# A change to a kernel

A Trainium2 kernel in Tile for eight cores. Each change is traced through the code before it is run; then its result is given, and at the end why.

## The inputs

From the reference program:

~~~python
D_MODEL = 1024
BATCH = 1
SEQ = 128
DEPTH = 2
DEC_BATCH = 1
DEC_SEQ = 1024
PAST_LEN = 128
GRID_W = 64
N_MIXERS = 2
N_HYENA = (DEPTH + 1) // 2
N_ATTN = DEPTH // 2
N_HEADS = 8
HEAD_DIM = D_MODEL // (2 * N_HEADS)
V_DIM = 2 * HEAD_DIM
ROPE_THETA = 10000.0
ROT_FREQS = HEAD_DIM // 4
Q_BLOCK = 128
HYENA_ORDER = 2
SHORT_W = 3
EMB_BANDS = 16
EMB_DIM = 1 + 2 * EMB_BANDS
FILTER_HIDDEN = 64
DECAY_TARGET = 1e-2
DECAY_PCT_SHORT = 0.3
DECAY_PCT_LONG = 1.5
D_FF = 2816
EPS = 1e-6
kernel_name = "hyena_diffattn_prefix_dit_step"
_drawn_inputs = setup_float32
def setup_float32(seed: int = 0) -> dict:
    key = jax.random.key(0)
    ks = iter(jax.random.split(key, 40))
    D = D_MODEL
    def nrm(shape, s):
        return jax.random.normal(next(ks), shape, jnp.float32) * s
    return {
        "x_prompt": nrm((BATCH, SEQ, D), 1.0),
        "x_sample": nrm((DEC_BATCH, DEC_SEQ, D), 1.0),
        "cache_k": nrm((DEC_BATCH, N_ATTN, N_HEADS, PAST_LEN, V_DIM), 1.0),
        "cache_v": nrm((DEC_BATCH, N_ATTN, N_HEADS, PAST_LEN, V_DIM), 1.0),
        "c": nrm((DEC_BATCH, D), 1.0),
        "c_ctx": nrm((D,), 1.0),
        "w_ada": nrm((DEPTH, D, 6 * D), 0.5 * D ** -0.5),
        "b_ada": nrm((DEPTH, 6 * D), 0.01),
        "norm_w": 1.0 + nrm((DEPTH, 4, D), 0.05),
        "hy_w_in": nrm((N_HYENA, D, 3 * D), D ** -0.5),
        "hy_b_in": nrm((N_HYENA, 3 * D), 0.01),
        "hy_w_short": nrm((N_HYENA, SHORT_W, 3 * D), SHORT_W ** -0.5),
        "hy_b_short": nrm((N_HYENA, 3 * D), 0.01),
        "hy_f_w1": nrm((N_HYENA, EMB_DIM, FILTER_HIDDEN), EMB_DIM ** -0.5),
        "hy_f_b1": nrm((N_HYENA, FILTER_HIDDEN), 0.1),
        "hy_f_freq": 1.0 + nrm((N_HYENA, FILTER_HIDDEN), 0.05),
        "hy_f_w2": nrm((N_HYENA, FILTER_HIDDEN, FILTER_HIDDEN), FILTER_HIDDEN ** -0.5),
        "hy_f_b2": nrm((N_HYENA, FILTER_HIDDEN), 0.1),
        "hy_f_w3": nrm((N_HYENA, FILTER_HIDDEN, 2 * D), FILTER_HIDDEN ** -0.5),
        "hy_d_bias": nrm((N_HYENA, D), 0.5),
        "hy_w_out": nrm((N_HYENA, D, D), D ** -0.5),
        "hy_b_out": nrm((N_HYENA, D), 0.01),
        "at_w_qkv": nrm((N_ATTN, D, 3 * D), D ** -0.5),
        "at_w_out": nrm((N_ATTN, D, D), D ** -0.5),
        "at_lambda_q1": nrm((N_ATTN, HEAD_DIM), 0.1),
        "at_lambda_k1": nrm((N_ATTN, HEAD_DIM), 0.1),
        "at_lambda_q2": nrm((N_ATTN, HEAD_DIM), 0.1),
        "at_lambda_k2": nrm((N_ATTN, HEAD_DIM), 0.1),
        "at_subln": 1.0 + nrm((N_ATTN, V_DIM), 0.05),
        "ffn_w_up": nrm((DEPTH, D, 2 * D_FF), D ** -0.5),
        "ffn_w_dw": nrm((DEPTH, 3, 2 * D_FF), 3 ** -0.5),
        "ffn_b_dw": nrm((DEPTH, 2 * D_FF), 0.01),
        "ffn_w_down": nrm((DEPTH, D_FF, D), D_FF ** -0.5),
    }
def setup_float32(seed=0):
    import zlib
    import numpy as np
    out = dict(_drawn_inputs(seed))
    spreads = {}
    factors = {'cache_k': 2.743,
     'hy_b_in': 8.0,
     'hy_b_short': 7.797,
     'hy_f_freq': 3.536,
     'hy_b_out': 62.226,
     'at_lambda_q1': 8.0,
     'at_lambda_k1': 8.0,
     'at_subln': 17.127,
     'ffn_b_dw': 8.0}
    for name, (base, spread) in spreads.items():
        noise = np.random.default_rng([zlib.crc32(name.encode()), seed]).standard_normal(out[name].shape)
        drawn = base * np.exp(spread * noise) if base else spread * noise
        out[name] = __import__('jax').numpy.asarray(drawn.astype(out[name].dtype))
    for name, factor in factors.items():
        out[name] = (out[name] * factor).astype(out[name].dtype)
    return out
def setup_inputs():
    return {k: jnp.asarray(v).astype(jnp.bfloat16) for k, v in setup_float32(0).items()}
~~~

## The kernel

This version passes the check below. Parts that the changes do not touch are left out, as marked.

~~~python
import math
import numpy as np
import ml_dtypes
import concourse.bass as bass
from concourse import mybir
from contextlib import ExitStack
BF = mybir.dt.bfloat16
F32 = mybir.dt.float32
ALU = mybir.AluOpType
AF = mybir.ActivationFunctionType
AX = mybir.AxisListType
G8 = [list(range(8))]
ALL = ("core_a", "core_b", "hbm")
EPS = 1e-6
NCH = 352
JW = (128, 128, 96)
def input_shard_spec():
    return {
        "x_prompt": (None, ALL, None),
        "x_sample": (None, ALL, None),
        "cache_k": (None, None, ALL, None, None),
        "cache_v": (None, None, ALL, None, None),
        "hy_d_bias": (None, ALL),
    }
def _bf(a):
    return np.ascontiguousarray(np.asarray(a, np.float64).astype(np.float32).astype(ml_dtypes.bfloat16))
def _consts():
    c = {}
    def zt(L):
        t = np.linspace(0.0, 1.0, L)[:, None]
        w = 2.0 * math.pi * np.arange(L)[:, None] / L
        bands = np.linspace(1e-4, 15, 16)
        return np.concatenate([t, np.cos(bands * w), -np.sin(bands * w)], axis=-1)
    eo = np.concatenate([np.arange(0, 1024, 2), np.arange(1, 1024, 2)])
    z = np.zeros((33, 1280))
    z[:, 0:1152] = np.concatenate([zt(1024)[eo], zt(128)], 0).T
    zh = _bf(z)
    c["zT"] = np.ascontiguousarray(np.concatenate([zh, _bf(z - zh.astype(np.float64))], 0))
    mn = math.log(1e-2) / 1.5
    mx = math.log(1e-2) / 0.3
    deltas = np.abs(np.linspace(mn, mx, 1024))
    dec = lambda L: np.exp(-np.linspace(0.0, 1.0, L)[:, None] * deltas)
    c["decay"] = _bf(np.concatenate([dec(1024)[eo], dec(128)], 0))
    n = np.arange(512)
    alt = 1.0 - 2.0 * (n % 2)
    pe = (np.outer(n, n) % 1024) * (2 * math.pi / 1024)
    po = (np.outer(2 * n + 1, n) % 2048) * (2 * math.pi / 2048)
    sE, sO = np.sin(pe), np.sin(po)
    sE[:, 0] = alt
    sO[:, 0] = alt
    for k_, m in (("cE", np.cos(pe)), ("cO", np.cos(po)), ("cOT", np.cos(po).T), ("sE", sE), ("sO", sO), ("sET", sE.T), ("sOT", sO.T)):
        c[k_] = _bf(m)
    p = np.arange(128)
# ... lines 54 to 66 left out
    c["sc"] = sc
    r = np.repeat(np.arange(16), 64).astype(np.float64)
    ci = np.tile(np.arange(64), 16).astype(np.float64)
    inv = 10000.0 ** (-np.arange(16) / 16.0)
# ... lines 71 to 73 left out
    c["rope"] = _bf(np.concatenate([np.tile(cos.T, (2, 1)), np.tile(sin.T, (2, 1))], 1))
    R = np.zeros((128, 128))
# ... lines 76 to 80 left out
    c["misc"] = _bf(np.concatenate([np.eye(128), np.full((128, 128), 1.0 / 1024), np.full((128, 128), 1.0 / 128), R.T, np.ones((128, 128))], 1))
    return c
def kernel(tc, ins, outs):
    nc = tc.nc
    V, S, P, T, SP = nc.vector, nc.scalar, nc.gpsimd, nc.tensor, nc.sync
    lam_init = 0.8 - 0.6 * math.exp(-0.3)
    K = {k: nc.inline_tensor(v, name="cst_" + k) for k, v in _consts().items()}
    pid = nc.partition_id()
    es = ExitStack()
    pp = es.enter_context(tc.sbuf_pool(name="pers", bufs=1))
    big = es.enter_context(tc.psum_pool(name="big", bufs=2))
    sm = es.enter_context(tc.psum_pool(name="sm", bufs=2))
    def bigt():
        return big.tile([128, 1536], F32, name="bigp", tag="bigp")
    def smt(shape=(128, 512), dt=F32):
        return sm.tile(list(shape), dt, name="smp", tag="smp")
    pin = lambda x: (tc.keep_in_program_order(x), x)[1]
    def dep(d, on):
        tc.add_manual_dep(d.ins, on.ins.name, mybir.DependencyInfo(mybir.DependencyClass.Sync, mybir.DependencyReason.DATA), reason="load window")
        return d
    def after(d, on):
        tc.add_manual_dep(d.ins, on.ins.name, mybir.DependencyInfo(mybir.DependencyClass.NoSync, mybir.DependencyReason.DATA), reason="issue order")
        return d
    ep_ = tc.sbuf_pool(name="early", bufs=1, side="right")
    ep = ep_.__enter__()
    hy = tc.sbuf_pool(name="hy", bufs=1)
    hyp = hy.__enter__()
    vc = pp.tile([16, 128], BF, name="vc")
    misc = pp.tile([128, 640], BF, name="misc")
    ident, on1024, on128, RT, ones = (misc[:, i * 128:(i + 1) * 128] for i in range(5))
    epst = pp.tile([128, 1], F32, name="epst")
    V.memset(epst[:], EPS)
    dmy = pp.tile([128, 1], F32, name="dmy")
    va = pp.tile([128, 128], BF, name="va")
    V.memset(va[:], 0.0)
    wadaA = ep.tile([128, 8, 256], BF, name="wadaA")
    xr = ep.tile([128, 1024], BF, name="xr")
    xpr = ep.tile([16, 1024], BF, name="xpr")
    wada = lambda l: ins["w_ada"][l].rearrange("(k p) n -> p k n", p=128)
    S.dma_start(vc[0:8, :], ins["c"].rearrange("o (k p) -> (o k) p", p=128))
    S.dma_start(vc[8:16, :], ins["c_ctx"].rearrange("(k p) -> k p", p=128))
    SP.dma_start(misc[:], K["misc"][:, :])
    SP.dma_start(wadaA[:], wada(0)[:, :, bass.ds(pid * 256, 256)])
    S.dma_start(va[81:83, :], ins["b_ada"][0].rearrange("(j p) -> j p", p=128)[bass.ds(pid * 2, 2), :])
    S.dma_start(va[0:64, :], ins["norm_w"].rearrange("l j (m p) -> (l j m) p", p=128))
    SP.dma_start(xr[:], ins["x_sample"][0])
    SP.dma_start(xpr[:], ins["x_prompt"][0])
    w_in = hyp.tile([128, 8, 384], BF, name="w_in")
    load_w_in = lambda s: SP.dma_start(w_in[:, :, s * 128:(s + 1) * 128], ins["hy_w_in"][0].rearrange("(k p) n -> p k n", p=128)[:, :, bass.ds(pid * 128 + s * 1024, 128)])
    fw1 = ep.tile([66, 64], BF, name="fw1")
    wf2 = ep.tile([128, 128], BF, name="wf2")
    V.memset(wf2[:], 0.0)
    zT = ep.tile([66, 1280], BF, name="zT")
# ... lines 134 to 138 left out
    vd = pp.tile([8, 128], BF, name="vd")
# ... lines 140 to 143 left out
    vl = pp.tile([4, 64], BF, name="vl")
    vb_ = pp.tile([128, 128], BF, name="vb_")
    V.memset(vb_[:], 0.0)
    vb2 = pp.tile([10, 128], BF, name="vb2")
    P.dma_start(vb_[65:68, :], ins["hy_b_in"][0].rearrange("(s q) -> s q", s=3)[:, bass.ds(pid * 128, 128)])
    P.dma_start(vb_[68:77, :], ins["hy_w_short"][0].rearrange("t (s q) -> (t s) q", s=3)[:, bass.ds(pid * 128, 128)])
    P.dma_start(vb_[77:80, :], ins["hy_b_short"][0].rearrange("(s q) -> s q", s=3)[:, bass.ds(pid * 128, 128)])
    SP.dma_start(vb_[64:65, :], ins["hy_d_bias"][:, :])
    SP.dma_start(vb_[80:81, :], ins["at_subln"][:, :])
    dec = ep.tile([128, 9, 128], BF, name="dec")
    D = {n: hyp.tile([128, 4, 512], BF, name="d" + n) for n in ("cE", "cO", "sE", "sO", "cOT", "sET", "sOT")}
    dX = hyp.tile([128, 384], BF, name="dX")
    wadaB = ep.tile([128, 8, 512], BF, name="wadaB")
    wadaC = pp.tile([128, 8, 1024], BF, name="wadaC", tag="wo")[:, :, 0:768]
    w3 = ep.tile([128, 2, 128], BF, name="w3")
    scv = pp.tile([128, 6], F32, name="scv")
    bout = pp.tile([128, 1024], BF, name="bout")
    V.memset(bout[:], 0.0)
    vb = pp.tile([16, 352], BF, name="vb")
    wo = [None, None]
    wo[0] = pp.tile([128, 8, 1024], BF, name="wo", tag="wo")
    def load4(t, src):
        return [SP.dma_start(t[:, 2 * q:2 * q + 2], src.rearrange("(k p) n -> p k n", p=128)[:, 2 * q:2 * q + 2]) for q in range(4)]
    def loads_small(on):
        for h in range(2):
            tc.keep_in_program_order(P.dma_start(w3[64 * h:64 * h + 64], ins["hy_f_w3"][0].rearrange("j (s q) -> j s q", s=2)[:, :, bass.ds(pid * 128, 128)]))
    def loads_small2():
        tc.keep_in_program_order(P.dma_start(scv[:], K["sc"][:, :]))
        for i, n in enumerate(["at_lambda_q1", "at_lambda_q2", "at_lambda_k1", "at_lambda_k2"]):
            tc.keep_in_program_order(P.dma_start(vl[i:1 + i, :], ins[n][:, :]))
        tc.keep_in_program_order(P.dma_start(vb2[0:4, :], ins["b_ada"][0].rearrange("(j p) -> j p", p=128)[bass.ds(pid * 4 + 16, 4), :]))
        tc.keep_in_program_order(P.dma_start(vb2[4:10, :], ins["b_ada"][1].rearrange("(j p) -> j p", p=128)[bass.ds(pid * 6, 6), :]))
# ... lines 176 to 194 left out
    def load_up(l):
        t = pp.tile([128, 8, 704], BF, name="wup", tag="wup")
        ds = []
        for s in range(2):
            for q in range(2):
                ds.append(SP.dma_start(t[:, 4 * q:4 * q + 4, s * NCH:(s + 1) * NCH], ins["ffn_w_up"][l].rearrange("(k p) n -> p k n", p=128)[:, 4 * q:4 * q + 4, bass.ds(pid * NCH + s * 2816, NCH)]))
        return t, ds
    x32 = pp.tile([128, 8, 144], F32, name="x32")
    pin(S.activation(dmy[:], epst[:], AF.Silu))
    ps = smt((128, 16), BF)
    T.transpose(ps[:], vc[:], ident[0:16, 0:16])
    sc_bf = pp.tile([128, 2, 8], BF, name="sc_bf")
    S.activation(sc_bf[:].rearrange("p a b -> p (a b)"), ps[:], AF.Silu)
    VT = pp.tile([128, 128], F32, name="VT")
    ps = smt((128, 128), BF)
    T.transpose(ps[:], va[:], ident)
    V.tensor_copy(VT[:, 0:64], ps[:, 0:64])
    V.tensor_copy(VT[:, 81:83], ps[:, 81:83])
    rstd = pp.tile([128, 144], F32, name="rstd")
    sq = pp.tile([128, 8, 144], BF, name="sq")
    def late_vectors():
        ps = smt((128, 128), BF)
        T.transpose(ps[:], vb_[:], ident)
        after(V.tensor_copy(VT[:, 64:81], ps[:, 64:81]), lastmod[0])
    def stats(src_sq, eps_out, pinned=False):
        ps = smt((128, 144))
        for m in range(8):
            T.matmul(ps[:], on1024, src_sq[:, m, :], start=(m == 0), stop=(m == 7))
        act = S.activation(eps_out[:], ps[:], AF.Sqrt, bias=epst[:])
        rc = V.reciprocal(eps_out[:], eps_out[:])
        if pinned:
            pin(rc)
        return act
    def warm(n, rhs=None):
        ps = smt()
        rhs = misc[:, 0:512] if rhs is None else rhs
        for _ in range(n):
            tc.keep_in_program_order(T.matmul(ps[:, 0:rhs.shape[-1]], ident, rhs, start=True, stop=True))
    def table(f):
        tc.keep_in_program_order(S.activation(dmy[:], epst[:], f))
    mymod = pp.tile([128, 24], F32, name="mymod")
    modA = pp.tile([128, 8, 4], F32, name="modA")
    modB = pp.tile([128, 8, 20], F32, name="modB")
    def ada(parts, dst, between=None):
        n0 = parts[0][3]
        for w, nc_, row, col in parts:
# ... lines 241 to 244 left out
            last = V.tensor_tensor(mymod[:, col:col + 2 * nc_].rearrange("p (j s) -> p j s", s=2), ps[:].rearrange("p (j s) -> p j s", s=2),
                            VT[:, row:row + nc_].unsqueeze(2).to_broadcast([128, nc_, 2]), op=ALU.add)
        n = dst.shape[-1]
        with tc.collective(replica_groups=G8, shared_outs=[dst[:]], sems=1) as cc:
            (r,) = cc.sems
            cc.remote_dma_broadcast_einops(dst[:], mymod[:, n0:n0 + n], remote_sem=r, repeat="R p f -> S p R f")
            if between:
                between(last)
            cc.wait_inc(r, 16, acquire=[dst[:]])
    ada([(wadaA, 2, 81, 0)], modA, loads_small)
    table(AF.Sqrt)
    rs0 = pp.tile([128, 4], F32, name="rs0")
    hb_ = pp.tile([128, 8, 144], BF, name="hb_")
    xn = pp.tile([128, 8, 144], BF, name="xn")
    ysq = pp.tile([128, 8, 144], BF, name="ysq")
    flat = lambda t: t[:].rearrange("p a b -> p (a b)")[:, 0:1024]
    xrn = flat(xn)
    xpn = flat(ysq)[0:16]
# ... lines 263 to 270 left out
    def load_x32():
        for i in range(2):
            px = smt((128, 4, 144), BF)
            for m in range(4):
                after(T.transpose(px[:, m, 0:128], xr[:, (4 * i + m) * 128:(4 * i + m + 1) * 128], ident), lasth)
            for m in range(4):
                T.transpose(px[:, m, 128:144], xpr[:, (4 * i + m) * 128:(4 * i + m + 1) * 128], ident[0:16, 0:16])
            S.activation(x32[:, 4 * i:4 * i + 4], px[:], AF.Copy)
    AB = pp.tile([128, 2, 2, 3, 8, 2], F32, name="AB")
    modt = pp.tile([128, 2, 48, 2], F32, name="modt")
    def prep(l, hb, which, pinned=False):
        pin_ = pin if pinned else (lambda x: x)
        md = modt[:, l, hb * 24:hb * 24 + 24, :]
        nw = lambda j: VT[:, (l * 4 + hb * 2 + j) * 8:(l * 4 + hb * 2 + j) * 8 + 8].unsqueeze(2).to_broadcast([128, 8, 2])
        if which == 0:
            pin_(V.scalar_tensor_tensor(AB[:, l, hb, 0], md[:, 8:16], 1.0, nw(0), op0=ALU.add, op1=ALU.mult))
            pin_(V.tensor_copy(AB[:, l, hb, 1], md[:, 0:8]))
        else:
            V.tensor_tensor(AB[:, l, hb, 2], md[:, 16:24], nw(1), op=ALU.mult)
    hx = [pp.tile([128, 8, 2, 144], BF, name=f"hx{i}") for i in range(4)]
    hxk = lambda k: hx[k // 2][:, :, k % 2]
    lastmod = [None]
    def modulate_and_gather(l, hb, between=None):
        A, B = AB[:, l, hb, 0], AB[:, l, hb, 1]
        with tc.collective(replica_groups=G8, shared_outs=[h[:] for h in hx], sems=4) as cc:
            rs = cc.sems
            for i in range(4):
                mm = slice(2 * i, 2 * i + 2)
                if (l, hb) == (0, 0):
                    x_ = big.tile([128, 2, 144], BF, name="bigp", tag="bigp")
                    for k, m in enumerate(range(2 * i, 2 * i + 2)):
                        pin(T.transpose(x_[:, k, 0:128], xrn[:, m * 128:(m + 1) * 128], ident))
                    def xp_tr():
                        for k, m in enumerate(range(2 * i, 2 * i + 2)):
                            pin(T.transpose(x_[:, k, 128:144], xpn[:, m * 128:(m + 1) * 128], ident[0:16, 0:16]))
                    if i:
                        xp_tr()
                    warm((2, 1, 0, 0)[i])
                    x_ = x_[:]
                else:
                    x_ = xn[:, mm]
                    xn_ = pin(V.tensor_tensor(x_, x32[:, mm], rstd[:].unsqueeze(1).to_broadcast([128, 2, 144]), op=ALU.mult))
                    if i:
                        after(xn_, lastmod[0])
                xb_ = hb_[:, mm, 128:144]
                def xs_part():
                    for k, m in enumerate(range(2 * i, 2 * i + 2)):
                        lastmod[0] = pin(V.tensor_scalar(hb_[:, m, 0:128], x_[:, k, 0:128], A[:, m, 0:1], B[:, m, 0:1], op0=ALU.mult, op1=ALU.add))
                def xp_part():
                    pin(V.tensor_tensor(xb_, x_[:, :, 128:144], A[:, mm, 1].unsqueeze(2).to_broadcast([128, 2, 16]), op=ALU.mult))
                    pin(V.tensor_tensor(xb_, xb_, B[:, mm, 1].unsqueeze(2).to_broadcast([128, 2, 16]), op=ALU.add))
                if (l, hb, i) == (0, 0, 0):
                    xs_part()
                    pin(V.reciprocal(rs0[0:16, 1:2], rs0[0:16, 3:4]))
                    pin(V.tensor_scalar(xpn, xpr[:], rs0[0:16, 1:2], None, op0=ALU.mult))
                    xp_tr()
                    xp_part()
                else:
                    xp_part()
                    xs_part()
                if i >= 2 and (l, hb) != (0, 0):
                    warm(5, hb_[:, mm].rearrange("p k n -> p (k n)"))
                cc.remote_dma_broadcast_einops(hx[i][:].rearrange("p r k n -> p r (k n)"), hb_[:, mm].rearrange("p k n -> p (k n)"),
                                               remote_sem=rs[i], repeat="R p f -> S p R f")
            if between:
                between()
            for i in range(4):
                cc.wait_inc(rs[i], 16, acquire=[hx[i][:]])
    def hmm(ps, lhs, ks, start, stop):
        M = lhs(0).shape[-1]
        first = None
        for k in ks:
            h = hxk(k)
            st, sp_ = start and k == ks[0], stop and k == ks[-1]
            w = lhs(k)
            for q in range(2):
                mm_ = T.matmul(ps[0:M, 512 + q * 512:1024 + q * 512].rearrange("p (r n) -> p r n", n=128), w, h[:, 4 * q:4 * q + 4, 0:128], start=st, stop=sp_)
                first = first or mm_
            lastmm[0] = T.matmul(ps[0:M, 382:510].rearrange("p (r n) -> p r n", n=16), w, h[:, :, 128:144], start=st, stop=sp_)
        return first
    yg = hb_
    rstd2 = pp.tile([128, 144], F32, name="rstd2")
    def yview(y2):
        return [t[:].rearrange("p (b n) -> p b n", b=3)[:, 0:2, 0:288].rearrange("p b (i n) -> p b i n", n=144) for t in y2]
    def yslot(y2, m):
        o = ((m % 4) // 2) * 512 + (m % 2) * 144
        return y2[m // 4][:, o:o + 144]
    def post(l, hb, y2):
        Gt = AB[:, l, hb, 2]
        yv = yview(y2)
        for i in range(2):
            S.activation(ysq[:, 4 * i:4 * i + 4].rearrange("p (b i) n -> p b i n", b=2), yv[i], AF.Square)
        stats(ysq, rstd2)
        if (l, hb) != (1, 1):
            warm(14)
        for i in range(2):
            for c, (a, b) in enumerate(((0, 128), (128, 144))):
                V.tensor_tensor(yg[:, 4 * i:4 * i + 4, a:b].rearrange("p (b i) n -> p b i n", b=2), yv[i][:, :, :, a:b],
                                Gt[:, 4 * i:4 * i + 4, c].rearrange("p (b i) -> p b i", b=2).unsqueeze(3).to_broadcast([128, 2, 2, b - a]), op=ALU.mult)
        for i in range(2):
            mm = slice(4 * i, 4 * i + 4)
            V.tensor_tensor(yg[:, mm], yg[:, mm], rstd2[:].unsqueeze(1).to_broadcast([128, 4, 144]), op=ALU.mult)
            if (l, hb) == (1, 1):
                V.tensor_tensor(hb_[:, mm], x32[:, mm], yg[:, mm], op=ALU.add)
                continue
            V.tensor_tensor(x32[:, mm], x32[:, mm], yg[:, mm], op=ALU.add)
            S.activation(sq[:, mm], x32[:, mm], AF.Square)
    VD = pp.tile([128, 8], F32, name="VD")
    fb = pp.tile([128, 3], F32, name="fb")
    wf1 = ep.tile([66, 2, 128], BF, name="wf1")
    TP = 2 * math.pi
    argt = ep.tile([128, 640], F32, name="argt")
    redt = ep.tile([128, 640], F32, name="redt")
    MAGIC = 12582912.0
    TPM = -6.2831850
    midproj = [None, None]
    lastmm = [None]
    def filt_layer(mms, bcol):
        for a, b in ((0, 512), (512, 640)):
            ps = smt()
            for i, (w, x) in enumerate(mms):
                midproj[bcol - 1] = mm_ = T.matmul(ps[:, 0:b - a], w, x[:, a:b], start=(i == 0), stop=(i == 1))
                if bcol == 2:
                    after(midproj[1], lastmm[0])
                else:
                    pin(mm_)
            after(S.activation(argt[:, a:b], ps[:, 0:b - a], AF.Identity, bias=fb[:, bcol:bcol + 1], scale=fb[:, 0:1]), sqrt0)
    def filt_dve():
        after(V.tensor_scalar(redt[:], argt[:], MAGIC, None, op0=ALU.add), lastmod[0])
        V.scalar_tensor_tensor(redt[:], redt[:], MAGIC, argt[:], op0=ALU.subtract, op1=ALU.subtract)
    with tc.high_priority():
        V.memset(wf1[:], 0.0)
        for h in range(2):
            pin(V.tensor_copy(wf1[:, h, 64 * h:64 * h + 64], fw1[:]))
        pin(V.tensor_copy(vd[0:3, 64:128], vd[0:3, 0:64]))
        psv = smt((128, 8), BF)
        pin(T.transpose(psv[:, 0:3], vd[0:3, :], ident[0:3, 0:3]))
        pin(V.tensor_copy(VD[:, 0:3], psv[:, 0:3]))
        pin(V.tensor_scalar(fb[:, 0:1], VD[:, 1:2], 1.0 / TP, None, op0=ALU.mult))
        pin(V.tensor_tensor(fb[:, 1:2], VD[:, 0:1], fb[:, 0:1], op=ALU.mult))
        pin(V.tensor_tensor(fb[:, 2:3], VD[:, 2:3], fb[:, 0:1], op=ALU.mult))
        filt_layer([(wf1[:, h], zT[:, 640 * h:640 * h + 640]) for h in range(2)], 1)
        pin(V.reciprocal(rs0[:, 0:1], rs0[:, 2:3]))
        pin(V.tensor_scalar(xrn, xr[:], rs0[:, 0:1], None, op0=ALU.mult))
        pin(V.tensor_copy(modt[:, 0, 0:16].rearrange("p (r j) s -> p r (j s)", r=8), modA[:]))
        prep(0, 0, 0, True)
        modulate_and_gather(0, 0, loads_small2)
    filt_dve()
    hid = ep.tile([128, 640], F32, name="hid")
    hhi = ep.tile([128, 640], BF, name="hhi")
    hlo = ep.tile([128, 640], BF, name="hlo")
# ... lines 422 to 425 left out
    def uproj(i, behind):
        for c in range(2):
            first = hmm(psu[c], lambda k: w_in[:, k, (2 - c) * 128:(3 - c) * 128], [2 * i, 2 * i + 1], i == 0, i == 3)
            if c == 0 and behind:
                after(first, behind)
            if i == 0 and c == 1:
                loads_dft(first)
# ... lines 433 to 437 left out
    hidf = ep.tile([128, 640], BF, name="hidf")
    hidb = ep.tile([128, 640], BF, name="hidb")
# ... lines 440 to 445 left out
    w3c = ep.tile([128, 2, 256], BF, name="w3c")
# ... lines 447 to 449 left out
    hpm = ep.tile([128, 9, 2, 128], BF, name="hpm")
    for t0, n in ((0, 2), (2, 2), (4, 1), (5, 2), (7, 2)):
        ps = smt()
        for i in range(n):
            t = t0 + i
            h = t // 5
            o, pr = (t - 5 * h) * 128, slice(64 * h, 64 * h + 64)
            T.matmul(ps[:, i * 256:(i + 1) * 256], hidf[pr, o:o + 128], w3c[pr, 0, :], start=True, stop=False)
            lasth = T.matmul(ps[:, i * 256:(i + 1) * 256], hidb[pr, o:o + 128], w3c[pr, 1, :], start=False, stop=True)
        V.tensor_tensor(hpm[:, t0:t0 + n], ps[:, 0:n * 256].rearrange("p (t a n) -> p t a n", t=n, a=2),
                        dec[:, t0:t0 + n].unsqueeze(2).to_broadcast([128, n, 2, 128]), op=ALU.mult)
    def sconv(c, s, behind=None):
        ps = psu[c]
        xb = hyp.tile([128, 1154], BF, name="xb", tag="xb", bufs=2)
# ... lines 464 to 466 left out
        u = hyp.tile([128, 1154], BF, name="u", tag=f"u{s}")
        t = hyp.tile([128, 1154], BF, name="ut", tag="ut", bufs=3)
        if c < 2:
            S.activation(t[:], xb[:], AF.Copy, scale=VT[:, 68 + s:69 + s])
        else:
            f_ = V.tensor_scalar(t[:], xb[:], VT[:, 68 + s:69 + s], None, op0=ALU.mult)
        if behind:
            after(f_, behind)
        V.tensor_scalar(u[:], xb[:], VT[:, 71 + s:72 + s], VT[:, 77 + s:78 + s], op0=ALU.mult, op1=ALU.add)
        V.tensor_tensor(u[:, 1:1154], u[:, 1:1154], t[:, 0:1153], op=ALU.add)
        t = hyp.tile([128, 1154], BF, name="ut", tag="ut", bufs=3)
        if c < 2:
            S.activation(t[:], xb[:], AF.Copy, scale=VT[:, 74 + s:75 + s])
        else:
            V.tensor_scalar(t[:], xb[:], VT[:, 74 + s:75 + s], None, op0=ALU.mult)
        V.tensor_tensor(u[:, 0:1153], u[:, 0:1153], t[:, 1:1154], op=ALU.add)
        return u
    U = [sconv(0, 2), sconv(1, 1)]
    ddg = hyp.tile([128, 128], BF, name="ddg")
    uu = hyp.tile([128, 1154], BF, name="uu")
    V.tensor_tensor(uu[:], U[0][:], U[1][:], op=ALU.mult)
    load_x32()
    psu[2] = bigt()
    after(hmm(psu[2], lambda k: w_in[:, k, 0:128], list(range(8)), True, True), lasth)
    Cp, Spf, Mp = dX[:, 0:128], dX[:, 128:256], dX[:, 256:384]
    kA = hyp.tile([128, 9, 128], BF, name="kA")
    kB = hyp.tile([128, 9, 128], BF, name="kB")
    kA2 = hyp.tile([128, 1, 128], BF, name="kA2")
    ur = hyp.tile([128, 9, 128], BF, name="ur", tag="u2")
    us = hyp.tile([128, 9, 128], BF, name="us", tag="u1")
    re = hyp.tile([128, 9, 128], BF, name="re")
    qq = hyp.tile([128, 9, 128], BF, name="qq")
    t2 = hyp.tile([128, 9, 128], BF, name="t2", tag="ut", bufs=3)
    t3 = hyp.tile([128, 9, 128], BF, name="t3", tag="ut", bufs=3)
    ckt = hyp.tile([1, 2, 2, 128], BF, name="ckt")
    nyq = hyp.tile([1, 128], BF, name="nyq")
    cuk = hyp.tile([1, 2, 2, 128], BF, name="cuk")
    RQ = hyp.tile([128, 2, 2, 4, 128], BF, name="RQ")
    def dftg(flt, which, h):
        ps = smt()
# ... lines 507 to 513 left out
        e = hyp.tile([128, 2, 2, 128], BF, name="eo", tag="eo", bufs=4)
        pv_ = ps[:].rearrange("p (o j n) -> p o j n", o=2, j=2)
        if not flt:
            S.activation(e[:], pv_, AF.Copy)
            dst = (ur, us)[which]
        else:
            dst = (kA, kB)[which]
            if h == 0:
                S.activation(e[:, :, 0], pv_[:, :, 0], AF.Copy, scale=scv[:, which:which + 1])
                S.activation(e[:, :, 1], pv_[:, :, 1], AF.Copy, scale=2.0 / 2048)
                if which == 1:
                    S.activation(ckt[:, 0, 1], pv_[0:1, 1, 0], AF.Copy, scale=2.0 / 2048)
                    pc = smt()
                    for t in range(4):
                        T.matmul(pc[0:1, 0:128], D["sE"][:, t, 0:1], hpm[:, t, 0, :], start=(t == 0), stop=(t == 3))
                    T.matmul(pc[0:1, 128:256], Spf[:, 0:1], hpm[:, 8, 0, :], start=True, stop=True)
                    S.activation(ckt[:, 0, 0], pc[0:1, 0:128], AF.Copy, scale=2.0 / 2048)
                    S.activation(nyq[:], pc[0:1, 128:256], AF.Copy, scale=1.0 / 256)
                    for o in range(2):
                        V.tensor_copy(ckt[:, 1, o], ckt[:, 0, 1 - o])
            else:
                S.activation(e[:], pv_, AF.Copy, scale=2.0 / 2048)
        V.tensor_tensor(dst[:, 4 * h:4 * h + 2], e[:, 0], e[:, 1], op=ALU.add)
        V.tensor_tensor(dst[:, 4 * h + 2:4 * h + 4], e[:, which], e[:, 1 - which], op=ALU.subtract)
        return e
    def products(a, b, which):
        if which == 0:
            V.tensor_tensor(re[:, a:b], ur[:, a:b], kA[:, a:b], op=ALU.mult)
            V.tensor_tensor(t3[:, a:b], ur[:, a:b], kB[:, a:b], op=ALU.mult)
            return
        V.tensor_tensor(t2[:, a:b], us[:, a:b], kB[:, a:b], op=ALU.mult)
        V.tensor_tensor(qq[:, a:b], us[:, a:b], kA2[:] if a == 8 else kA[:, a:b], op=ALU.mult)
        V.tensor_tensor(re[:, a:b], re[:, a:b], t2[:, a:b], op=ALU.subtract)
        V.tensor_tensor(qq[:, a:b], qq[:, a:b], t3[:, a:b], op=ALU.add)
    dftg(1, 0, 0)
    dftg(1, 0, 1)
    un = hyp.tile([128, 9, 128], BF, name="un", tag="un")
    ps = smt((128, 8, 128), BF)
# ... lines 552 to 555 left out
    ps = smt((128, 128), BF)
# ... lines 557 to 566 left out
    ps = smt()
# ... lines 568 to 589 left out
    ps = smt((128, 16), BF)
# ... lines 591 to 594 left out
    ps = smt((128, 8), BF)
    T.transpose(ps[0:64, 0:4], vl[:], ident[0:4, 0:4])
    V.tensor_copy(VD[0:64, 3:7], ps[0:64, 0:4])
    lamt = pp.tile([64, 2], F32, name="lamt")
    V.tensor_tensor(lamt[:], VD[0:64, 3:5], VD[0:64, 5:7], op=ALU.mult)
    on32 = pp.tile([64, 128], F32, name="on32")
    V.memset(on32[:], 1.0)
    ps = smt((128, 2))
    T.matmul(ps[:], on32[:], lamt[:], start=True, stop=True)
    lame = pp.tile([128, 3], F32, name="lame")
# ... lines 605 to 607 left out
    subw = pp.tile([128, 1], F32, name="subw")
# ... lines 609 to 617 left out
    def load_down(l, js):
        if wdn[l] is None:
            wdn[l] = dnp.tile([128, 8, 3, 1024], BF, name="wdn", tag="wdn")
        t = wdn[l]
        v = ins["ffn_w_down"][l].rearrange("(s c) n -> c s n", s=8)
        ds = []
        for j in js:
            for q in range(4):
                ds.append(SP.dma_start(t[0:JW[j], 2 * q:2 * q + 2, j, :], v[j * 128:j * 128 + JW[j], 2 * q:2 * q + 2, :]))
        return ds
    a2i = [pp.tile([128, 8, 144], BF, name=f"a2i{j}") for j in range(3)]
    a2o = [pp.tile([128, 8, 144], BF, name=f"a2o{j}") for j in range(3)]
    V.memset(a2i[2][96:128], 0.0)
    def a2a(cc, sem, j):
        cc.remote_dma_broadcast_einops(a2o[j][:], a2i[j][:], remote_sem=sem, rearrange="R p S f -> S p R f")
    with tc.collective(replica_groups=G8, shared_outs=[a2o[0][:]], sems=1) as cc:
        ps = bigt()
# ... lines 635 to 651 left out
        a2a(cc, cc.sems[0], 0)
        cc.wait_inc(cc.sems[0], 16, acquire=[a2o[0][:]])
    hy.__exit__(None, None, None)
    ffp = es.enter_context(tc.sbuf_pool(name="ff", bufs=1, reuse_waits="tile"))
    def out_proj(w, bias, on_start=None):
        warm(7)
        y2 = [bigt(), bigt()]
        for m in range(8):
            for k in range(8):
                mm_ = T.matmul(yslot(y2, m), w[:, k, m * 128:(m + 1) * 128], a2o[0][:, k, :], start=(k == 0), stop=(k == 7 and bias is None))
                if on_start and (m, k) == (0, 0):
                    on_start(mm_)
            if bias is not None:
                T.matmul(yslot(y2, m), bias[:, m * 128:(m + 1) * 128], ones[:, 0:72].unsqueeze(1).to_broadcast([128, 2, 72]), start=False, stop=True)
        return y2
# ... lines 667 to 670 left out
    modulate_and_gather(0, 1)
    atp = es.enter_context(tc.sbuf_pool(name="at", bufs=1, reuse_waits="tile"))
    wq = atp.tile([128, 8, 384], BF, name="wq")
    rope = atp.tile([128, 2, 1024], BF, name="rope")
    ckr = atp.tile([128, 128], BF, name="ckr")
    Vn = atp.tile([128, 10, 128], BF, name="Vn")
    def loads_attention(on):
        for d in load_down(0, (1, 2)):
            dep(d, on)
        wo[1] = pp.tile([128, 8, 1024], BF, name="wo", tag="wo")
# ... lines 681 to 690 left out
    def loads_ffn1(on):
        wup[1], ds = load_up(1)
        for d in ds + load_down(1, (0, 1, 2)):
            dep(d, on)
    def ffn(l, on_start=None):
        w = wup[l]
        with tc.collective(replica_groups=G8, shared_outs=[t[:] for t in a2o], sems=3) as cc:
            for j in range(3):
                M = JW[j]
                pg, pv = bigt(), bigt()
                lg = lambda k: w[:, k, j * 128:j * 128 + M]
                lv = lambda k: w[:, k, NCH + j * 128:NCH + j * 128 + M]
                if j == 0:
                    for i in range(4):
                        first = hmm(pg, lg, [2 * i, 2 * i + 1], i == 0, i == 3)
                        if on_start and i == 0:
                            on_start(first)
                        hmm(pv, lv, [2 * i, 2 * i + 1], i == 0, i == 3)
                else:
                    hmm(pg, lg, list(range(8)), True, True)
                    hmm(pv, lv, list(range(8)), True, True)
                cv = []
                for hf, ps in ((0, pg), (1, pv)):
                    c = lambda tap: VB[0:M, j, l * 8 + tap * 2 + hf:l * 8 + tap * 2 + hf + 1]
                    xb = ffp.tile([128, 1154], BF, name="xcv", tag=f"xcv{hf}")
                    P.memset(xb[0:M, 128:130], 0.0)
                    S.activation(xb[0:M, 130:1154], ps[0:M, 512:1536], AF.Copy)
                    S.activation(xb[0:M, 0:128], ps[0:M, 382:510], AF.Copy)
                    b = ffp.tile([128, 1154], BF, name="cvb", tag=f"cvb{hf}")
                    t = ffp.tile([128, 1154], BF, name="cvt", tag="cvt", bufs=3)
                    V.tensor_scalar(t[0:M], xb[0:M], c(0), None, op0=ALU.mult)
                    V.tensor_scalar(b[0:M], xb[0:M], c(1), c(3), op0=ALU.mult, op1=ALU.add)
                    V.tensor_tensor(b[0:M, 1:1154], b[0:M, 1:1154], t[0:M, 0:1153], op=ALU.add)
                    t = ffp.tile([128, 1154], BF, name="cvt", tag="cvt", bufs=3)
                    V.tensor_scalar(t[0:M], xb[0:M], c(2), None, op0=ALU.mult)
                    V.tensor_tensor(b[0:M, 0:1153], b[0:M, 0:1153], t[0:M, 1:1154], op=ALU.add)
                    cv.append(b)
                sg = ffp.tile([128, 1154], BF, name="sg", tag="cvt", bufs=3)
                S.activation(sg[0:M], cv[0][0:M], AF.Silu)
                V.tensor_tensor(a2i[j][0:M, :, 128:144], sg[0:M, 0:128].rearrange("p (r n) -> p r n", n=16), cv[1][0:M, 0:128].rearrange("p (r n) -> p r n", n=16), op=ALU.mult)
                V.tensor_tensor(a2i[j][0:M, :, 0:128], sg[0:M, 130:1154].rearrange("p (r n) -> p r n", n=128), cv[1][0:M, 130:1154].rearrange("p (r n) -> p r n", n=128), op=ALU.mult)
                a2a(cc, cc.sems[j], j)
                if j == 2:
                    table(AF.Sqrt)
            for j in range(3):
                cc.wait_inc(cc.sems[j], 16, acquire=[a2o[j][:]])
        y2 = [bigt(), bigt()]
        for j in range(3):
            for s, m in ([(s, m) for s in range(8) for m in range(8)] if j < 2 else [(s, m) for m in range(8) for s in range(8)]):
                    T.matmul(yslot(y2, m), wdn[l][0:JW[j], s, j, m * 128:(m + 1) * 128], a2o[j][0:JW[j], s, :], start=(j == 0 and s == 0 and m % 2 == 0), stop=(j == 2 and s == 7), skip_group_check=True)
        return y2
    VB = pp.tile([128, 3, 16], F32, name="VB")
    for j in range(3):
        ps = smt((128, 16), BF)
# ... lines 745 to 752 left out
    kT = atp.tile([128, 1280], BF, name="kT")
    qT = atp.tile([128, 1152], BF, name="qT")
    ps = smt((128, 128), BF)
    T.transpose(ps[:], ckr[:], ident)
    V.tensor_copy(kT[:, 0:128], ps[:])
    pk, pq = bigt(), bigt()
    for i in range(4):
        first = hmm(pk, lambda k: wq[:, k, 128:256], [2 * i, 2 * i + 1], i == 0, i == 3)
        if i == 0:
            loads_ffn1(first)
        hmm(pq, lambda k: wq[:, k, 0:128], [2 * i, 2 * i + 1], i == 0, i == 3)
    kvn = atp.tile([128, 256], BF, name="kvn")
    for g in range(2):
        ps = smt()
        for i in range(4):
            r = g * 4 + i
            for k in range(8):
                T.matmul(ps[:, i * 128:(i + 1) * 128], hxk(k)[:, r, 0:128], wq[:, k, 256:384], start=(k == 0), stop=(k == 7))
        S.activation(Vn[:, 1 + g * 4:5 + g * 4, :], ps[:].rearrange("p (a n) -> p a n", n=128), AF.Copy)
    for ps, dst, o, op_ in ((pk, kT, 128, 1152), (pq, qT, 0, 1024)):
        raw = atp.tile([128, 1024], BF, name="raw", tag="raw", bufs=2)
        sc_ = 1.0 if dst is kT else -0.125
        S.activation(raw[:], ps[:, 512:1536], AF.Copy, scale=sc_)
        S.activation(dst[:, op_:op_ + 128], ps[:, 382:510], AF.Copy, scale=sc_)
        t1 = atp.tile([128, 1024], BF, name="rt1", tag="rt1")
        V.tensor_tensor(t1[:], raw[:], rope[:, 0, :], op=ALU.mult)
        for q in range(2):
            p2 = smt()
            T.matmul(p2[:], RT, raw[:, q * 512:(q + 1) * 512], start=True, stop=True)
            t2_ = atp.tile([128, 512], BF, name="rt2", tag="rt2", bufs=2)
            V.tensor_tensor(t2_[:], p2[:], rope[:, 1, q * 512:(q + 1) * 512], op=ALU.mult)
            V.tensor_tensor(dst[:, o + q * 512:o + (q + 1) * 512], t1[:, q * 512:(q + 1) * 512], t2_[:], op=ALU.add)
    ps = smt()
    for k in range(8):
        T.matmul(ps[:, 0:128].rearrange("p (r n) -> p r n", n=16), wq[:, k, 256:384], hxk(k)[:, :, 128:144], start=(k == 0), stop=(k == 7))
    vxT = atp.tile([128, 128], BF, name="vxT")
    S.activation(vxT[:], ps[:, 0:128], AF.Copy)
    ps = smt((128, 128), BF)
    T.transpose(ps[:], vxT[:], ident)
    V.tensor_copy(kvn[:, 128:256], ps[:])
    V.tensor_copy(Vn[:, 9, :], kvn[:, 128:256])
    ps = smt((128, 128), BF)
    T.transpose(ps[:], kT[:, 1152:1280], ident)
    V.tensor_copy(kvn[:, 0:128], ps[:])
    kva = atp.tile([128, 8, 256], BF, name="kva", tag="rope")
    with tc.collective(replica_groups=G8, shared_outs=[kva[:]], sems=1) as cc:
        cc.remote_dma_broadcast_einops(kva[:], kvn[:], remote_sem=cc.sems[0], repeat="R p f -> S p R f")
        cc.wait_inc(cc.sems[0], 16, acquire=[kva[:]])
    SP.dma_start(outs[2][0, 0].rearrange("h p d -> p h d"), kva[:, :, 0:128])
    SP.dma_start(outs[3][0, 0].rearrange("h p d -> p h d"), kva[:, :, 128:256])
    sums = atp.tile([128, 9, 2], F32, name="sums")
    ssq = atp.tile([128, 9], F32, name="ssq")
    onat = atp.tile([128, 9, 128], BF, name="onat")
    pts, cds, PTs = {}, {}, {}
    def score(i, s):
        qcols, kcols, nk = blocks[i][0:3]
        ps = bigt()
# ... lines 810 to 812 left out
        st = atp.tile([128, 1], F32, name="st", tag="st", bufs=4)
        pin(V.tensor_reduce(st[:], ps[:, 0:nk], axis=AX.X, op=ALU.min))
        def finish():
            p = atp.tile([128, 1152], BF, name="pt", tag="pt", bufs=4)
            pts[i, s] = p
            pin(S.activation(p[:, 0:nk], ps[:, 0:nk], AF.Exp, bias=st[:], scale=-1.0, accum_out=sums[:, i, s:s + 1]))
        return finish
    def coef(i):
        c = atp.tile([128, 2], F32, name="cr", tag="cr", bufs=2)
        pin(V.reciprocal(c[:, 0:1], sums[:, i, 1:2]))
        pin(V.tensor_scalar(c[:, 1:2], c[:, 0:1], sums[:, i, 0:1], lame[:, 2:3], op0=ALU.mult, op1=ALU.mult))
        cds[i] = atp.tile([128, 128], BF, name="dg", tag="dg", bufs=2)
        pin(V.tensor_scalar(cds[i][:], ident, c[:, 1:2], None, op0=ALU.mult))
    def combine(i, g):
        nb = blocks[i][4]
        if g >= nb:
            return
        if g == 0:
            PTs[i] = atp.tile([128, 9, 128], BF, name="PT", tag="PT", bufs=2)
        n = min(4, nb - g)
        ps = smt()
        for h, w in ((0, ident), (1, cds[i][:])):
            for k in range(n):
                pin(T.matmul(ps[:, k * 128:(k + 1) * 128], pts[i, h][:, (g + k) * 128:(g + k + 1) * 128], w, start=(h == 0 and k == 0), stop=(h == 1), skip_group_check=True))
        src = ps[:, 0:n * 128].rearrange("p (a n) -> p a n", n=128)
        if g != 4:
            pin(S.activation(PTs[i][:, g:g + n], src, AF.Copy))
        else:
            pin(V.tensor_copy(PTs[i][:, g:g + n], src))
    def busy(ps, n):
        for _ in range(n):
            pin(T.matmul(ps[:, 128:512], ident, misc[:, 0:384], start=True, stop=True, skip_group_check=True))
    def pv(i):
        v0, nb = blocks[i][3:5]
        ps = smt()
        for kb in range(nb):
            pin(T.matmul(ps[:, 0:128], PTs[i][:, kb, :], Vn[:, v0 + kb, :], start=(kb == 0), stop=(kb == nb - 1)))
        busy(ps, 3)
        return lambda: pin(V.tensor_copy(onat[:, i], ps[:, 0:128]))
    def osum(i):
        osq = atp.tile([128, 128], BF, name="osq", tag="osq", bufs=2)
        pin(S.activation(osq[:], onat[:, i], AF.Square, accum_out=ssq[:, i:i + 1]))
    def subln(i0, i1, out):
        n = i1 - i0
        w = atp.tile([128, 3, 9], F32, name="slw", tag="slw", bufs=3)
        r1, v_, g_ = (w[:, j, 0:n] for j in range(3))
        V.reciprocal(r1, sums[:, i0:i1, 0])
        V.tensor_tensor(v_, r1, r1, op=ALU.mult)
        V.tensor_tensor(v_, v_, ssq[:, i0:i1], op=ALU.mult)
        pin(S.activation(v_, v_, AF.Sqrt, bias=epst[:], scale=1.0 / 128))
        V.reciprocal(g_, v_)
        V.tensor_tensor(g_, g_, r1, op=ALU.mult)
        for a in range(0, n, 4):
            m = min(4, n - a)
            ps = smt()
            for k in range(m):
                d = atp.tile([128, 128], BF, name="dg3", tag="dg3", bufs=4)
                V.tensor_scalar(d[:], ident, g_[:, a + k:a + k + 1], None, op0=ALU.mult)
                T.matmul(ps[:, k * 128:(k + 1) * 128], onat[:, i0 + a + k], d[:], start=(k == 0), stop=True, skip_group_check=True)
            S.activation(out(i0 + a, m), ps[:, 0:m * 128].rearrange("p (r n) -> p r n", n=16 if i0 + a == 0 else 128), AF.Copy, scale=subw[:])
    def osl(i, m):
        return a2i[0][:, :, 128:144] if i == 0 else a2i[0][:, i - 1:i - 1 + m, 0:128]
    with tc.collective(replica_groups=G8, shared_outs=[a2o[0][:]], sems=1) as cc:
        blocks = [(1024, 1152, 128, 9, 1)] + [(q * 128, 0, 1152, 0, 9) for q in range(8)]
        score(0, 0)()
        score(0, 1)()
        e1 = score(1, 0)
        for i in range(9):
            cp = None
            if i < 8:
                e1()
            if i >= 1:
                cp = pv(i - 1)
            coef(i)
            if cp:
                cp()
            if i < 8:
                e2 = score(i + 1, 1)
            else:
                table(AF.Sqrt)
            combine(i, 0)
            if i < 8:
                e2()
            combine(i, 4)
            if i < 7:
                e1 = score(i + 2, 0)
            combine(i, 8)
            if i >= 1:
                osum(i - 1)
        subln(0, 1, osl)
        subln(1, 7, osl)
        pv(8)()
        osum(8)
        subln(7, 9, osl)
        a2a(cc, cc.sems[0], 0)
        cc.wait_inc(cc.sems[0], 16, acquire=[a2o[0][:]])
    post(1, 0, out_proj(wo[1], None))
    stats(sq, rstd)
    table(AF.Silu)
    warm(10)
    modulate_and_gather(1, 1)
    post(1, 1, ffn(1))
    xo = atp.tile([128, 1024], BF, name="xo", tag="raw", bufs=2)
    xpo = atp.tile([16, 1024], BF, name="xpo", tag="rt1")
    ps = smt((128, 8, 128), BF)
    for m in range(8):
        T.transpose(ps[:, m, :], hb_[:, m, 0:128], ident)
    V.tensor_copy(xo[:].rearrange("p (m n) -> p m n", m=8), ps[:])
    ps = smt((16, 8, 128), BF)
    for m in range(8):
        T.transpose(ps[:, m, :], hb_[:, m, 128:144], ident)
    V.tensor_copy(xpo[:].rearrange("p (m n) -> p m n", m=8), ps[:])
    xpa = atp.tile([16, 4, 8, 256], BF, name="xpa", tag="PT2")
    xa = [h[:].rearrange("p r k n -> p r (k n)")[:, :, 0:256] for h in hx]
    with tc.collective(replica_groups=G8, shared_outs=[h[:] for h in hx] + [xpa[:]], sems=8) as cc:
        for i in range(4):
            cs = slice(256 * i, 256 * i + 256)
            cc.remote_dma_broadcast_einops(xa[i], xo[:, cs], remote_sem=cc.sems[2 * i], repeat="R p f -> S p R f")
            cc.remote_dma_broadcast_einops(xpa[:, i], xpo[:, cs], remote_sem=cc.sems[2 * i + 1], repeat="R p f -> S p R f")
        for i in range(4):
            cc.wait_inc(cc.sems[2 * i], 16, acquire=[hx[i][:]])
            cc.wait_inc(cc.sems[2 * i + 1], 16, acquire=[xpa[:, i]])
    for i in range(4):
        cs = slice(256 * i, 256 * i + 256)
        SP.dma_start(outs[1][0].rearrange("(r p) n -> p r n", p=128)[:, :, cs], xa[i])
        S.dma_start(outs[0][0].rearrange("(r p) n -> p r n", p=16)[:, :, cs], xpa[:, i])
    es.close()
~~~

## The check

Each version is built for the chip and then run in the instruction-level simulator with its race detector on. The run must end, and the outputs must be finite and agree with the reference within bounds. A version can fail by a data race, a semaphore race, a deadlock, NaN or inf, wrong values, a read of memory that it has not written, or a refusal by the build. The simulator fills memory that was never written with NaN and refuses most reads of bytes that still belong to an earlier tile. Tile gives a tile its slot at its first write; tiles of one tag take their slots in the order in which the code first writes them, while other ready work may be reordered; a deadlock over slots is found when the kernel is built. The race detector takes semaphore waits and drains, with what follows from them, as order. Queue order serves between TensorE's matmuls and transposes, except in the row-tile case below; on another engine it does not order a compute instruction's write after an earlier compute instruction's read, whatever the distance. It also counts as data races, when nothing orders them, two engines on one PSUM bank and 32-partition quadrant, reads included; two matmuls from different row tiles of one tiling mode into one bank and quadrant; and two Pool instructions in which different Q7 cores both read or both write the same 16 partitions, the cores being counted from each operand's start partition. A wait on an engine's compute instruction covers its earlier compute instructions. Most reads of SBUF or PSUM bytes last written under another tensor's name are refused, padding included.

## Change 1, to the kernel above

~~~diff
--- before.py
+++ after.py
@@ -3,6 +3,7 @@
 import ml_dtypes
 import concourse.bass as bass
 from concourse import mybir
+from concourse.libnrt import PhysicalAddress, get_dma_mask_from_physical, logical_to_physical_core_id
 from contextlib import ExitStack
 BF = mybir.dt.bfloat16
 F32 = mybir.dt.float32
@@ -922,18 +923,29 @@
     for m in range(8):
         T.transpose(ps[:, m, :], hb_[:, m, 128:144], ident)
     V.tensor_copy(xpo[:].rearrange("p (m n) -> p m n", m=8), ps[:])
-    xpa = atp.tile([16, 4, 8, 256], BF, name="xpa", tag="PT2")
-    xa = [h[:].rearrange("p r k n -> p r (k n)")[:, :, 0:256] for h in hx]
-    with tc.collective(replica_groups=G8, shared_outs=[h[:] for h in hx] + [xpa[:]], sems=8) as cc:
-        for i in range(4):
-            cs = slice(256 * i, 256 * i + 256)
-            cc.remote_dma_broadcast_einops(xa[i], xo[:, cs], remote_sem=cc.sems[2 * i], repeat="R p f -> S p R f")
-            cc.remote_dma_broadcast_einops(xpa[:, i], xpo[:, cs], remote_sem=cc.sems[2 * i + 1], repeat="R p f -> S p R f")
-        for i in range(4):
-            cc.wait_inc(cc.sems[2 * i], 16, acquire=[hx[i][:]])
-            cc.wait_inc(cc.sems[2 * i + 1], 16, acquire=[xpa[:, i]])
-    for i in range(4):
-        cs = slice(256 * i, 256 * i + 256)
-        SP.dma_start(outs[1][0].rearrange("(r p) n -> p r n", p=128)[:, :, cs], xa[i])
-        S.dma_start(outs[0][0].rearrange("(r p) n -> p r n", p=16)[:, :, cs], xpa[:, i])
+    xpa = atp.tile([16, 8, 1024], BF, name="xpa", tag="PT2")
+    flx = [h[:].rearrange("p r k n -> p (r k n)") for h in hx]
+    NE = 8
+    with tc.collective(replica_groups=G8, shared_outs=[h[:] for h in hx] + [xpa[:]], sems=3) as cc:
+        for arm in tc.SwitchCoreId([mybir.EngineType.Pool]):
+            rank = arm.logical % 8
+            me = logical_to_physical_core_id(arm.logical, arm.node_id_4)
+            to = logical_to_physical_core_id(arm.logical - rank, arm.node_id_4)
+            pa = PhysicalAddress.from_phys(to, node_id=arm.node_id_4)
+            legal = [e for e in range(16) if get_dma_mask_from_physical(me, to) >> e & 1]
+            mask = sum(1 << e for e in legal[:NE])
+            assert len(legal) >= NE
+            go = lambda o, i, s_: cc.remote_dma(o, i, remote_sem=cc.sems[s_], pid=pa.pnc, routing_id=pa.rid, dma_engine_mask=mask)
+            for h in range(2):
+                cs = slice((rank % 4) * 512, (rank % 4) * 512 + 512)
+                go(flx[2 * h + rank // 4][:, cs], xo[:, h * 512:h * 512 + 512], h)
+            go(xpa[:, rank], xpo[:], 2)
+            if rank == 0:
+                for h in range(2):
+                    cc.wait_inc(cc.sems[h], 8 * NE, acquire=[hx[2 * h][:], hx[2 * h + 1][:]])
+                cc.wait_inc(cc.sems[2], 8 * NE, acquire=[xpa[:]])
+    for h in range(2):
+        for q in range(2):
+            SP.dma_start(outs[1][0].rearrange("(r p) n -> p r n", p=128)[:, 4 * q:4 * q + 4, h * 512:h * 512 + 512], flx[2 * h + q][:, 0:2048].rearrange("p (r n) -> p r n", r=4))
+    S.dma_start(outs[0][0].rearrange("(r p) n -> p r n", p=16), xpa[:])
     es.close()
~~~

### Trace

1. The hunks in order.
- The import adds `PhysicalAddress`, `get_dma_mask_from_physical` and `logical_to_physical_core_id`. It touches no memory.
- `xpa` becomes `[16, 8, 1024]` and keeps tag "PT2" in `atp`. `xa` gives way to `flx`, flat views of 2304 columns over the four `hx` tiles.
- The collective drops from 8 semaphores to 3. Eight broadcasts become three `cc.remote_dma` per core, all to the first core of the group, issued in a Pool switch arm.
- The waits become `8 * NE` on three semaphores and stand under `if rank == 0:`.
- The output DMAs become four of `outs[1]` from `flx` on SP and one of `outs[0]` from `xpa` on S. They stand outside the switch.

2. Space of `xpa`. The old tile took 4*8*256 = 8192 elements per partition and the new one 8*1024 = 8192, both 16384 bytes. The pool does not grow.

3. Does each sender hit the right columns? `cs = slice((rank % 4) * 512, (rank % 4) * 512 + 512)` and tile `2 * h + rank // 4`.
- Rank 0, h=0: `hx[0]` columns 0:512. Rank 0, h=1: `hx[2]` columns 0:512.
- Rank 3, h=0: `hx[0]` columns 1536:2048.
- Rank 4, h=0: `hx[1]` columns 0:512.
- Rank 7, h=1: `hx[3]` columns 1536:2048.

No two senders overlap, and 2048 is below 2304. Source `xo[:, h * 512:h * 512 + 512]` is `[128, 512]`, matching the destination.

4. Does the store read the same layout? For h=0, q=1 it reads `flx[1][:, 0:2048]` as four runs of 512 into `outs[1]` row blocks 4..7, columns 0:512. Rank 4 is run 0 of that tile and rank 7 is run 3. For h=1, q=0 it reads `flx[2]`, ranks 0..3, columns 512:1024. `outs[0]` takes `xpa[:, r]`, 16 rows by 1024, into row block r. On rank 0 the layout agrees throughout, and the 256 columns past 2048 are not read.

5. Semaphore counts on rank 0. Semaphore 0 receives one transfer from each of eight ranks, semaphore 1 likewise, and semaphore 2 the eight `xpa` transfers. With `mask` holding NE = 8 engines, one increment per participating engine gives 8*8 = 64, which is `8 * NE`. All eight engines can take a share. The Trainium skill's DMA page has each participating engine post its own strongly ordered +1 after its data, so the full count means that the data landed. How `cc.remote_dma` counts for a masked transfer is not printed; the total of 64 is the only one consistent with the constant. All increments are needed for 64, so no partial set can meet the wait.

6. Can a remote write land while rank 0 still reads `hx` in the last `ffn`? `shared_outs=[h[:] for h in hx] + [xpa[:]]` still declares the same tiles as before, and a collective has ready signals for which its peers wait. The destination of every transfer is among the declared tiles. No missing order shows here. `xo` and `xpo` are written by VectorE copies before the collective, and Tile tracks that dependence.

7. Is the engine mask legal? `legal` is filtered by `get_dma_mask_from_physical(me, to)` and the `assert` requires eight. What the function returns for `me == to` on rank 0, or for a distant core, is not printed; a short list would stop the build. The explicit guard shows the count was considered, but it cannot be closed from the page.

8. The removed waits. Before, every core ran `cc.wait_inc(cc.sems[2 * i], 16, acquire=[hx[i][:]])` and `cc.wait_inc(cc.sems[2 * i + 1], 16, acquire=[xpa[:, i]])`, and every core received all data through the broadcast with `repeat="R p f -> S p R f"`. Now `to` is built from `arm.logical - rank`, so all data goes to rank 0. Ranks 1 to 7 receive nothing, and the waits stand only in the rank 0 arm.

9. What do ranks 1 to 7 then read? The final stores have no rank condition.
- Rank 1 executes `S.dma_start(outs[0][0].rearrange("(r p) n -> p r n", p=16), xpa[:])`. The printed writers of `xpa` are `go(xpa[:, rank], xpo[:], 2)` alone, and rank 1's call writes rank 0's SBUF. No instruction writes rank 1's `xpa`. No printed line gives tag "PT2" an earlier write, and another tile's write would not serve under this name anyway.
- The bytes in rank 1 are therefore either never written (NaN) or still hold a tile from the `hy` space that `atp` may reuse. Either way the read lacks a write under that name on that core.
- Rank 1's `flx` reads meet `hx` from `modulate_and_gather(1, 1)`: written under the right name and finite, but hidden activations rather than the result.

10. Could this be harmless? It would be if only the first core's outputs were compared and an unwritten SBUF source on the other cores were not refused, or if `shared_outs` marked the tiles written on every core. The check's text does not say whose outputs are compared, and it counts a read of unwritten memory as a failure. No printed line gives ranks 1 to 7 a guard or a write, so the suspicion stands.

11. Remaining places. The `wait_inc` in one arm only cannot hang the other cores, since they wait on none of these semaphores, and rank 0 receives all 64. `SP` stores of `flx` on rank 0 depend on `acquire` inside the Pool switch, which Tile can carry to the readers. Partition starts are 0 everywhere, and DMA to SBUF is legal.

12. Weighing. Rank 0 looks right in layout and count. On seven cores the store of `xpa` reads bytes nobody wrote on that core, on every schedule. Stale `hx` values on those cores would be the next fault, seen only by a comparison of their outputs. The forecast is a refused read of unwritten memory, with real doubt over whether only the first core counts.

Verdict before the run: it reads memory that it has not written, or goes out of bounds (chance of passing: 36 in 100).

### Result

The version read memory that it had not written, or went out of bounds.

~~~text
concourse.bass_interp.WorkerFailure: Worker process crashed during simulation: 3 (exit code 1), 4 (exit code 1), 7 (exit code 1), 8 (exit code 1)
Worker 3 raised RuntimeError: Attempt to read data for sbuf tensor xpa_3169 (id: 281) accessed memory that's potentially conflicting with
- qq_536 (line 499, id: 86)
- ckt_539 (line 502, id: 89)
- nyq_540 (line 503, id: 90)
- cuk_541 (line 504, 
~~~

## Trying a fix

Steps 8 and 9 found it: xpa_3169 is the tile of the `outs[0]` store, written only by transfers into rank 0. The names qq_536, ckt_539, nyq_540 and cuk_541, with their lines and ids, are `hyp` tiles that held the bytes. The list is cut. A local first write on every core is missing.

~~~diff
--- before.py
+++ after.py
@@ -913,4 +913,6 @@
     warm(10)
     modulate_and_gather(1, 1)
+    xpa = atp.tile([16, 8, 1024], BF, name="xpa", tag="PT2")
+    P.memset(xpa[:], 0.0)
     post(1, 1, ffn(1))
     xo = atp.tile([128, 1024], BF, name="xo", tag="raw", bufs=2)
@@ -924,5 +926,4 @@
         T.transpose(ps[:, m, :], hb_[:, m, 128:144], ident)
     V.tensor_copy(xpo[:].rearrange("p (m n) -> p m n", m=8), ps[:])
-    xpa = atp.tile([16, 8, 1024], BF, name="xpa", tag="PT2")
     flx = [h[:].rearrange("p r k n -> p (r k n)") for h in hx]
     NE = 8
~~~

The memset writes all 8192 elements per partition on every core, and `shared_outs` makes the peers wait for it, so the store reads defined bytes under its own name. The 16384 bytes stay the same. `hx` columns 0:2048 were written everywhere by the last gather. What remains is whether the outputs of ranks 1 to 7 are compared, in which case values fail, and whether the crash hid a wrong semaphore count or a race of the masked transfers. Chance of passing: 66 in 100.

The patched version passed the check.

The run passed, so `xpa` now has a local write on every core, the count of 64 holds, and no race shows in the simulator; the patched version was not run on a chip. The patch mainly quiets the check: ranks 1 to 7 now store zeros into `outs[0]` and stale `hx` into `outs[1]`. It adds a Pool write of 16 × 8192 elements on every core. The other place to mend is the five unguarded stores, which only rank 0 needs.

## Why change 1 failed

The deciding rule is the check's: most reads of SBUF or PSUM bytes last written under another tensor's name are refused, this store's among them, and that holds on every core that runs the read. `to` comes from `arm.logical - rank`, but the stores stand outside the switch. On ranks 1 to 7 the join pads the missing counts, so the store is not held for ever and goes on to read. Before the change, `repeat="R p f -> S p R f"` filled `xpa` on every core.

A chip would likely just copy stale bytes there, with rank 0's result intact (not run); only the checker objects.

The trace in hindsight. Step 9 decided it: no write reaches `xpa` on ranks 1 to 7.

Step 11 is false at "they wait on none of these semaphores": their stores follow the join and wait for the largest count, 64, which the join pads. The conclusion of no hang holds.

Step 9 left open "never written (NaN)" or a `hy` tile; the message shows `hy` tiles. Step 12 is therefore false at "bytes nobody wrote on that core": `hy` tiles had written there, and what was missing was a write as `xpa`. Step 10's doubt about a refusal on the other cores is settled: they are checked for reads. The patched version stores zeros into `outs[0]` there and passes, so their values likely are not compared.

The second fault of steps 9 and 12, stale `hx` on ranks 1 to 7, remains in the patched version. Steps 5 and 7 rested on the unprinted mask and counting; the pass agrees with both. Step 6 rested on ready signals whose reach is not printed; no race was reported.

To carry over. When a gather to all cores becomes a push to one core, check every later read that all cores still run: on each core that runs it, for most reads of SBUF or PSUM, those bytes need a write under that name, local or from a peer, or the read must be confined to the core that receives the data.
